# A change to a kernel

A Trainium2 kernel in Tile. Each change is traced through the code before it is run; then its result is given, and at the end why.

## The inputs

From the reference program:

~~~python
D_MODEL = 1024
BATCH = 1
SEQ = 512
DEPTH = 1
D_MIX = D_MODEL
A_WIDTH = D_MIX // 4
A_GROUPS = 4
A_GROUP_DIM = A_WIDTH // A_GROUPS
A_CHUNK = 128
B_WIDTH = D_MIX // 4
B_EXPAND = 64
B_HEADS = B_WIDTH // B_EXPAND
B_KDIM = B_EXPAND
B_VDIM = B_WIDTH // B_HEADS
B_FDIM = B_HEADS * B_KDIM
B_CHUNK = 128
C_WIDTH = D_MIX - A_WIDTH - B_WIDTH
C_HEAD_DIM = 64
C_HEADS = C_WIDTH // C_HEAD_DIM
C_BLOCK = 128
COL_WIDTHS = (A_WIDTH, A_WIDTH, A_WIDTH,
              B_FDIM, B_FDIM, B_WIDTH, B_WIDTH,
              C_WIDTH, C_WIDTH, C_WIDTH, C_WIDTH, C_HEADS)
D_IN = 3 * A_WIDTH + 2 * B_FDIM + 2 * B_WIDTH + 4 * C_WIDTH + C_HEADS
NORM_EPS = 1e-6
F_FLOOR = 1e-30
DEPTH_2 = 2
N_MIXERS = 2
N_LAYERS_A = (DEPTH_2 + 1) // 2
N_LAYERS_B = DEPTH_2 // 2
D_FF = 2752
FFN_HALF = 0.5
ROPE_THETA = 500000.0
ROT_FRAC = 4
Q_BLOCK = 128
EPS = 1e-6
N_MOD = 9
A_HEADS = 16
A_HEAD_DIM = 64
A_KV_DIM = 64
IDX_HEADS = 8
IDX_DIM = 64
TOPK_MAX = 256
A_Q = A_HEADS * A_HEAD_DIM
def setup_inputs(seed=0):
    out = dict(first_inputs(seed))
    for name, value in second_inputs(seed + 1).items():
        if name != "x":
            out[name + "_2"] = value
    return out
def setup_inputs(seed=0):
    import zlib
    import numpy as np
    out = dict(_drawn_inputs(seed))
    spreads = {}
    factors = {'gmlp_ln_g': 6.423,
     'gmlp_ln_b': 28.315,
     'gmlp_b_s': 3.071,
     'hgrn_onorm_g': 3.442,
     'diff_lambda_2': 8.0,
     'diff_subln_2': 33.191}
    for name, (base, spread) in spreads.items():
        noise = np.random.default_rng([zlib.crc32(name.encode()), seed]).standard_normal(out[name].shape)
        drawn = base * np.exp(spread * noise) if base else spread * noise
        out[name] = __import__('jax').numpy.asarray(drawn.astype(out[name].dtype))
    for name, factor in factors.items():
        out[name] = (out[name] * factor).astype(out[name].dtype)
    return out
~~~

## The kernel

This version passes the check below. Parts that the changes do not touch are left out, as marked.

~~~python
import math
from contextlib import ExitStack
import numpy as np
import concourse.bass as bass
import concourse.tile as tile
from concourse import mybir
from concourse._compat import with_exitstack
from concourse.masks import make_identity
F32 = mybir.dt.float32
F32R = mybir.dt.float32r
I32 = mybir.dt.int32
AF = mybir.ActivationFunctionType
OP = mybir.AluOpType
AX = mybir.AxisListType
PSUM = bass.MemoryType.PSUM
DRAM = bass.MemoryType.DRAM
S = 512
NT = 4
D = 1024
KD = 8
DFF = 2752
EPS = 1e-6
BIG = 1.0e30
RAW = 2048
SPL = 1024
MAGIC = 0x5F3759DF
def dram(ap, offset, dims):
    return bass.AP(tensor=ap.tensor, offset=ap.offset + offset, ap=[list(d) for d in dims])
@with_exitstack
def tile_two_blocks(
    ctx: ExitStack,
    tc: tile.TileContext,
    x_in, norm_g, w_in, w_out, ln_g, ln_b, w_s, b_s, hgrn_lb, onorm_g, fox_b_f, final_g,
    c_in, positions, ada_w, ada_b, pre_norm, post_norm, ffn_gate, ffn_up, ffn_down,
    dsa_w_in, dsa_w_out, diff_w_in, diff_w_out, diff_lambda, diff_subln,
    out, stop=None,
):
    nc = tc.nc
    V, A, G, T, SY = nc.vector, nc.scalar, nc.gpsimd, nc.tensor, nc.sync
    consts = ctx.enter_context(tc.tile_pool(name="consts", bufs=1))
    xpool = ctx.enter_context(tc.tile_pool(name="xpool", bufs=1))
    hpool = ctx.enter_context(tc.tile_pool(name="hpool", bufs=1))
    rawp = ctx.enter_context(tc.tile_pool(name="rawp", bufs=3))
    splp = ctx.enter_context(tc.tile_pool(name="splp", bufs=3))
    work = ctx.enter_context(tc.tile_pool(name="work", bufs=2))
    small = ctx.enter_context(tc.tile_pool(name="small", bufs=4))
    modp = ctx.enter_context(tc.tile_pool(name="modp", bufs=2))
    psum = ctx.enter_context(tc.tile_pool(name="psum", bufs=1, space=PSUM))
    drp = ctx.enter_context(tc.tile_pool(name="drp", bufs=1, space=DRAM))
    BANKS = {"g": 4, "s": 2, "t": 1, "o": 1}
    def ps(tag, shape=(128, 512)):
        return psum.tile(list(shape), F32, name=f"ps_{tag}", bufs=BANKS[tag])
    x = xpool.tile([128, NT, D], F32, name="x0", tag="x")
    for i in range(NT):
        SY.dma_start(x[:, i, :], x_in[0, i * 128:(i + 1) * 128, :])
    ident = consts.tile([128, 128], F32, name="ident")
    make_identity(nc, ident)
    ones = consts.tile([128, 128], F32, name="ones")
    V.memset(ones, 1.0)
    def score_mask(pool):
        z = pool.tile([128, 512], F32, name="zmask")
        V.memset(z, 0.0)
        G.affine_select(z[:, 384:512], z[:, 384:512], pattern=[[-1, 128]], compare_op=OP.is_ge,
                        fill=BIG, base=0, channel_multiplier=1)
        return z
    vrow = work.tile([128, 3, 128], F32, name="w4")
    V.memset(vrow, 0.0)
# ... lines 68 to 71 left out
    for l in range(2):
        SY.dma_start(vrow[0:72, 1 + l, :], ada_b[l].rearrange("(k p) -> k p", p=128))
    vps = ps("t", [128, 3, 128])
    for l in range(3):
        T.transpose(vps[:, l, :], vrow[:, l, :], ident)
    vcol = consts.tile([128, 66], F32, name="vcol")
    V.tensor_copy(vcol, vps[:, 0, 0:66])
    bcol = consts.tile([128, 2, 72], F32, name="bcol")
    V.tensor_copy(bcol, vps[:, 1:3, 0:72])
    cond = consts.tile([128, KD], F32, name="cond")
    A.activation(cond, vcol[:, 8:16], AF.Silu)
    def rsqrt_(v, n):
        y = small.tile([128, n], F32, name=f"rs_y{n}")
        t = small.tile([128, n], F32, name=f"rs_t{n}")
        V.tensor_scalar(t.bitcast(I32), v.bitcast(I32), 1, None, op0=OP.arith_shift_right)
        V.tensor_scalar(y.bitcast(I32), t.bitcast(I32), -1, MAGIC, op0=OP.mult, op1=OP.add)
        for _ in range(3):
            V.tensor_tensor(t, y, y, op=OP.mult)
            V.scalar_tensor_tensor(t, t, -0.5, v, op0=OP.mult, op1=OP.mult)
            V.scalar_tensor_tensor(y, t, 1.5, y, op0=OP.add, op1=OP.mult)
        return y
    def rstd_of(ss, n, dim):
        v = small.tile([128, n], F32, name=f"rs_v{n}")
        V.tensor_scalar(v, ss, 1.0 / dim, EPS, op0=OP.mult, op1=OP.add)
        return rsqrt_(v, n)
    def raw_load(src_ap, a, b):
        r = rawp.tile([128, RAW], F32, name="raw")
        rv = r[:, :a * b].rearrange("p (a b) -> p a b", a=a)
        SY.dma_start(rv, src_ap)
        return rv
    def split(view, a, b):
        h = splp.tile([128, SPL], F32R, name="w_hi")
        l = splp.tile([128, SPL], F32R, name="w_lo")
        hv = h[:, :a * b].rearrange("p (a b) -> p a b", a=a)
        lv = l[:, :a * b].rearrange("p (a b) -> p a b", a=a)
        A.activation(hv, view, AF.Copy)
        V.tensor_tensor(lv, view, hv.bitcast(F32), op=OP.subtract)
        return hv, lv
    def slab(w2d, k0, nk, e0, ne):
        e = w2d.shape[-1]
        return dram(w2d, k0 * 128 * e + e0, [[e, 128], [128 * e, nk], [1, ne]])
    def new_h():
        hi = hpool.tile([128, KD, S], F32R, name="h_hi")
        lo = hpool.tile([128, KD, S], F32R, name="h_lo")
        return hi, lo
    def mm3(pt, wh, wl, xh, xl, first, last):
        T.matmul(pt, wh, xh, start=first, stop=False)
        T.matmul(pt, wh, xl, start=False, stop=False)
        T.matmul(pt, wl, xh, start=False, stop=last)
    def proj_t(w2d, e0, ne, h, evac):
        hh, hl = h
        et = 0
        for c0 in range(0, ne, 256):
            n = min(256, ne - c0)
            rv = raw_load(slab(w2d, 0, KD, e0 + c0, n), KD, n)
            for t0 in range(0, n, 128):
                m = min(128, n - t0)
                wh, wl = split(rv[:, :, t0:t0 + m], KD, m)
                pt = ps("g")
                for k in range(KD):
# ... lines 132 to 135 left out
    def proj_n(segs, n, h, evac, kt=KD):
        hh, hl = h
        pts = [ps("g") for _ in range(NT)]
        kr, ks = RAW // n, SPL // n
        for r0 in range(0, kt, kr):
            rk = min(kr, kt - r0)
            r = rawp.tile([128, RAW], F32, name="raw")
            rv = r[:, :rk * n].rearrange("p (a b) -> p a b", a=rk)
            o = 0
            for (w2d, e0, ne) in segs:
                SY.dma_start(rv[:, :, o:o + ne], slab(w2d, r0, rk, e0, ne))
                o += ne
            for s0 in range(0, rk, ks):
                sk = min(ks, rk - s0)
                wh, wl = split(rv[:, s0:s0 + sk, :], sk, n)
                for j in range(sk):
                    k = r0 + s0 + j
                    for i in range(NT):
                        tk = slice(i * 128, (i + 1) * 128)
                        p = pts[i][:, :n]
                        T.matmul(p, hh[:, k, tk], wh[:, j, :], start=k == 0, stop=False)
# ... lines 157 to 162 left out
    def run_bg(n=1):
        for _ in range(n):
            if bg:
                bg.pop(0)()
    mods = {}
    def gemv(layer, c0):
        rv = raw_load(slab(ada_w[layer], 0, KD, c0, 256), KD, 256)
        acc = rv[:, 0, :]
        V.tensor_scalar(acc, acc, cond[:, 0:1], None, op0=OP.mult)
        for k in range(1, KD):
            V.scalar_tensor_tensor(acc, rv[:, k, :], cond[:, k:k + 1], acc, op0=OP.mult, op1=OP.add)
        return acc
    def mod_scale_shift(layer, sub):
        m = mods.setdefault((layer, sub), {})
        def task(kind, qt):
            def go():
                if qt == 0:
                    m[kind] = modp.tile([128, KD], F32, name=f"mod{kind}")
                acc = gemv(layer, (3 * sub + kind) * D + qt * 256)
                dst = m[kind][:, qt * 2:qt * 2 + 2]
                pt = ps("t", [128, 2, 128])
                for j in range(2):
                    T.transpose(pt[:, j, :], acc[:, j * 128:(j + 1) * 128], ident)
                V.tensor_reduce(dst, pt, axis=AX.X, op=OP.add)
                o = (3 * sub + kind) * 8 + qt * 2
                V.tensor_tensor(dst, dst, bcol[:, layer, o:o + 2], op=OP.add)
                if kind == 1:
                    o = 16 + (layer * 3 + sub) * 8 + qt * 2
                    V.scalar_tensor_tensor(dst, dst, 1.0, vcol[:, o:o + 2], op0=OP.add, op1=OP.mult)
            return go
        return [task(kind, qt) for kind in range(2) for qt in range(4)]
    def mod_gate(layer, sub):
        m = mods.setdefault((layer, sub), {})
        def task(qt):
            def go():
                if qt == 0:
                    m["g"] = modp.tile([128, D], F32, name="gp", bufs=1)
                    r = rawp.tile([128, RAW], F32, name="raw")
                    SY.dma_start(r[:, 0:D], dram(ada_b, (layer * 9 + 3 * sub + 2) * D, [[0, 128], [1, D]]))
                    SY.dma_start(r[:, D:2 * D], dram(post_norm, (layer * 3 + sub) * D, [[0, 128], [1, D]]))
                    V.tensor_copy(m["g"], r[:, 0:D])
                    m["post"] = r[:, D:2 * D]
                acc = gemv(layer, (3 * sub + 2) * D + qt * 256)
                pt = ps("t", [128, 256])
                T.matmul(pt, ones, acc, start=True, stop=True)
                c = slice(qt * 256, (qt + 1) * 256)
                gv = m["g"][:, c]
                V.tensor_tensor(gv, pt, gv, op=OP.add)
                V.scalar_tensor_tensor(gv, gv, 1.0 if sub == 1 else 0.5, m["post"][:, c], op0=OP.mult, op1=OP.mult)
            return go
        return [task(qt) for qt in range(4)]
    class Norm:
        def __init__(self, scale, shift):
            self.scale, self.shift = scale, shift
            self.h = None
            self.xn = {}
        def tok(self, i, xn=None):
            ss = small.tile([128, 1], F32, name="ss_x")
            if xn is None:
                xn = work.tile([128, D], F32, name="w4")
            A.activation(xn, x[:, i, :], AF.Square, accum_out=ss)
            r = rstd_of(ss, 1, D)
            V.tensor_scalar(xn, x[:, i, :], r, None, op0=OP.mult)
            if self.h is None:
                self.h = new_h()
            hh, hl = self.h
            for b in range(2):
                pt = ps("to"[b], [128, 4, 128])
                for j in range(4):
                    k = b * 4 + j
                    T.transpose(pt[:, j, :], xn[:, k * 128:(k + 1) * 128], ident)
                for j in range(4):
                    k = b * 4 + j
                    if self.shift is None:
                        V.tensor_scalar(pt[:, j, :], pt[:, j, :], self.scale[:, k:k + 1], None, op0=OP.mult)
                    else:
                        V.tensor_scalar(pt[:, j, :], pt[:, j, :], self.scale[:, k:k + 1],
                                        self.shift[:, k:k + 1], op0=OP.mult, op1=OP.add)
                split_to(hh, hl, (slice(None), slice(b * 4, b * 4 + 4), slice(i * 128, (i + 1) * 128)), pt)
    def split_to(hh, hl, sl, src, copy_eng=None):
        A.activation(hh[sl], src, AF.Copy)
        V.tensor_tensor(hl[sl], src, hh[sl].bitcast(F32), op=OP.subtract)
    def residual_post(i, pa, pb, g):
        ss = small.tile([128, 2], F32, name="ss_y")
        j = work.tile([128, D], F32, name="w4")
        A.activation(j[:, :512], pa, AF.Square, accum_out=ss[:, 0:1])
        A.activation(j[:, 512:], pb, AF.Square, accum_out=ss[:, 1:2])
        s1 = small.tile([128, 1], F32, name="ss_1")
        V.tensor_tensor(s1, ss[:, 0:1], ss[:, 1:2], op=OP.add)
        r = rstd_of(s1, 1, D)
        for hf, p in ((0, pa), (1, pb)):
            c = slice(hf * 512, (hf + 1) * 512)
            V.scalar_tensor_tensor(p, p, r, g[:, c], op0=OP.mult, op1=OP.mult)
            V.tensor_tensor(x[:, i, c], p, x[:, i, c], op=OP.add)
        return j
    def out_proj(w2d, lhs, done, tail):
        rows = w2d.shape[0]
        kt = (rows + 127) // 128
        accs = [[ps(a), ps(b)] for a, b in ("to", "gg", "gg", "ss")]
        def block(i, k, half, wh, wl):
            xh, xl = lhs(k, i)
            for hf in range(2):
                c = slice(hf * 512, (hf + 1) * 512)
                p = accs[i][hf]
                T.matmul(p, xh, wh[:, c], start=k == 0, stop=False)
                if half:
                    T.matmul(p, xl, wl[0:64, c], start=False, stop=k == kt - 1)
                else:
                    T.matmul(p, xh, wl[:, c], start=False, stop=False)
                    T.matmul(p, xl, wh[:, c], start=False, stop=k == kt - 1)
        held = []
        k = 0
        while k < kt:
            half = rows - k * 128 < 128
            nk = 2 if rows - k * 128 >= 256 else 1
            r = rawp.tile([128, RAW], F32, name="raw")
            rv = r[:, :nk * D].rearrange("p (a b) -> p a b", a=nk)
            if half:
                SY.dma_start(rv[0:64, 0, :], w2d[k * 128:k * 128 + 64, :])
                SY.dma_start(rv[64:128, 0, :], w2d[k * 128:k * 128 + 64, :])
            else:
                SY.dma_start(rv, slab(w2d, k, nk, 0, D))
            for j in range(nk):
                wh, wl = split(rv[:, j:j + 1, :], 1, D)
                wh, wl = wh[:, 0, :], wl[:, 0, :]
                if k + j >= kt - tail:
                    held.append((k + j, half, wh, wl))
                else:
                    for i in range(NT):
                        block(i, k + j, half, wh, wl)
            k += nk
        for i in range(NT):
            for (kk, half, wh, wl) in held:
                block(i, kk, half, wh, wl)
            done(i, accs[i][0], accs[i][1])
    W0 = w_in[0]
    bg += mod_scale_shift(0, 0)
# ... lines 300 to 303 left out
    with tc.tile_pool(name="b1", bufs=1) as b1, tc.tile_pool(name="b1w", bufs=2) as b1w:
        zmask = score_mask(b1)
        bfb = b1.tile([128, 8], F32, name="bfb")
        SY.dma_start(bfb, dram(fox_b_f, 0, [[0, 128], [1, 8]]))
        qkT = xpool.tile([128, 8, S], F32, name="qkT", tag="x")
        qT, kT = qkT[:, 0:4, :], qkT[:, 4:8, :]
        proj_t(W0, 1792, 512, h, lambda e, p: A.activation(qT[:, e, :], p, AF.Copy, scale=-0.125))
        proj_t(W0, 2304, 512, h, lambda e, p: A.activation(kT[:, e, :], p, AF.Copy))
        vg = b1.tile([128, NT, 256], F32, name="vg")
        lf = b1.tile([128, NT, 8], F32, name="lf")
        def ev_avfl(i, p):
            A.activation(vg[:, i, :], p[:, 0:256], AF.Gelu_apprx_tanh)
            V.tensor_tensor(lf[:, i, :], p[:, 256:264], bfb, op=OP.add)
        proj_n([(W0, 256, 256), (W0, 3840, 8)], 264, h, ev_avfl)
        vF = b1.tile([128, NT, 512], F32, name="vF", tag="t3")
        proj_n([(W0, 2816, 512)], 512, h, lambda i, p: A.activation(vF[:, i, :], p, AF.Copy))
        az = b1.tile([128, NT, 8], F32, name="az")
        V.tensor_scalar(az, lf, -1.0, None, op0=OP.mult)
        V.tensor_tensor(az, az, lf, op=OP.min)
        A.activation(az, az, AF.Exp)
        A.activation(az, az, AF.Ln, bias=1.0)
        V.tensor_scalar(lf, lf, 0.0, None, op0=OP.min)
        V.tensor_tensor(lf, az, lf, op=OP.subtract)
        nlT = b1w.tile([8, S], F32, name="nlT", tag="s_sb", bufs=4)
        pt = ps("t", [8, S])
# ... lines 329 to 331 left out
        ncT = b1w.tile([8, S], F32, name="ncT", tag="s_sb", bufs=4)
        one8 = b1w.tile([8, S], F32, name="one8", tag="s_sb", bufs=4)
        V.memset(one8, 1.0)
        V.tensor_tensor_scan(ncT, one8, nlT, 0.0, op0=OP.mult, op1=OP.add)
        cq = b1.tile([128, NT, 8], F32, name="cq")
        pt = ps("t", [128, NT, 8])
# ... lines 338 to 340 left out
        c_dr = drp.tile([8, S], F32, name="c_dr")
        pcT = b1w.tile([8, S], F32, name="pcT", tag="s_sb", bufs=4)
        V.tensor_scalar(pcT, ncT, -1.0, None, op0=OP.mult)
        SY.dma_start(c_dr, pcT)
        yc = b1.tile([128, 4, S], F32, name="yc")
        for hd in range(8):
            pr, off = hd // 2, (hd % 2) * 64
            rows = slice(off, off + 64)
            ckb = b1w.tile([128, S], F32, name="ckb", bufs=1)
            cap = c_dr[hd:hd + 1, :]
            SY.dma_start(ckb, dram(cap, 0, [[0, 128], [1, S]]))
            ckd = b1w.tile([128, NT, 128], F32, name="ckd", bufs=1)
            G.tensor_tensor(ckd, ckb.rearrange("p (a b) -> p a b", a=NT),
                            zmask[:, None, 384:512].to_broadcast([128, NT, 128]), op=OP.add)
            PT = b1w.tile([128, NT, S], F32, name="PT", bufs=2)
            for qb in range(NT):
# ... lines 357 to 359 left out
                s = b1w.tile([128, S], F32, name="s_sb", bufs=4)
                mn = small.tile([128, 2], F32, name="mn")
# ... lines 362 to 367 left out
                mx = small.tile([128, 2], F32, name="mx")
                V.tensor_scalar(mx[:, 0:1], m, -1.0, cq[:, qb, hd:hd + 1], op0=OP.mult, op1=OP.add)
                V.tensor_scalar(mx[:, 1:2], mx[:, 0:1], -1.0, cq[:, qb, hd:hd + 1], op0=OP.mult, op1=OP.add)
                sm = small.tile([128, 2], F32, name="sm")
# ... lines 372 to 385 left out
        qH = b1.tile([128, 2, S], F32, name="qH")
        proj_t(W0, 768, 256, h, lambda e, p: A.activation(qH[:, e, :], p, AF.Silu))
        fz = b1.tile([128, 2, S], F32, name="fz")
        kH = b1.tile([128, 2, S], F32, name="kH")
        def ev_f(e, p):
            A.activation(fz[:, e, :], p, AF.Sigmoid)
            A.activation(kH[:, e, :], p, AF.Sigmoid, scale=-1.0)
        proj_t(W0, 1024, 256, h, ev_f)
        vH = b1.tile([128, NT, 256], F32, name="vH")
        proj_n([(W0, 1280, 256)], 256, h, lambda i, p: V.tensor_copy(vH[:, i, :], p))
        lbc = b1.tile([128, 2], F32, name="lbc")
        lbm = b1.tile([128, 2], F32, name="lbm")
# ... lines 398 to 400 left out
        V.tensor_tensor(lbc, lbc, lbm, op=OP.mult)
        V.tensor_tensor(lbc, lbc, lbc, op=OP.subtract)
        V.tensor_scalar(lbc, lbc, 0.0, 1.0 - 1e-6, op0=OP.max, op1=OP.min)
        V.tensor_scalar(lbm, lbc, -1.0, 1.0, op0=OP.mult, op1=OP.add)
        lmask = b1.tile([128, 8, 128], F32, name="lmask")
        it = b1w.tile([128, 128], I32, name="it", bufs=1)
        is_ = b1w.tile([128, 128], I32, name="is_", bufs=1)
        G.iota(it, pattern=[[1, 128]], base=0, channel_multiplier=0)
        G.iota(is_, pattern=[[0, 128]], base=0, channel_multiplier=1)
        V.tensor_tensor(is_, is_, it, op=OP.bitwise_xor)
        xf = b1w.tile([128, 128], F32, name="xf", bufs=1)
# ... lines 412 to 418 left out
        ob = b1.tile([128, 2, S], F32, name="ob")
        for pr in range(2):
# ... lines 421 to 426 left out
            hw = b1.tile([128, 4, S], F32, name="hw", tag="t3")
            b = hw[:, 0, :]
            levs = xpool.tile([128, 8, S], F32, name="levs", tag="x")
# ... lines 430 to 451 left out
            dec = b1w.tile([128, NT], F32, name="dec")
# ... lines 453 to 468 left out
            for n in range(NT):
                c = slice(n * 128, (n + 1) * 128)
                At = []
                for hh_ in range(2):
                    rows = slice(hh_ * 64, hh_ * 64 + 64)
                    tmp = b1w.tile([128, 8, 128], F32, name="tmp", tag="PT")
# ... lines 475 to 481 left out
                    at = b1w.tile([128, 128], F32, name="at", bufs=3)
# ... lines 483 to 497 left out
        bd = b1.tile([128, 128], F32, name="bd")
# ... lines 499 to 501 left out
        og = b1.tile([128, 1], F32, name="og")
        SY.dma_start(og[0:64, :], onorm_g.rearrange("a p -> p a"))
        SY.dma_start(og[64:128, :], onorm_g.rearrange("a p -> p a"))
        for pr in range(2):
            sq = b1w.tile([128, S], F32, name="s_sb", bufs=4)
# ... lines 507 to 509 left out
            v = b1w.tile([128, S], F32, name="s_sb", bufs=4)
# ... lines 511 to 514 left out
        gT = b1.tile([128, 2, S], F32, name="gT")
        proj_t(W0, 0, 256, h, lambda e, p: A.activation(gT[:, e, :], p, AF.Gelu_apprx_tanh))
        lng = b1.tile([128, 256], F32, name="lng", tag="t1a")
        lnb = b1.tile([128, 256], F32, name="lnb", tag="t1b")
        SY.dma_start(lng, dram(ln_g, 0, [[0, 128], [1, 256]]))
        SY.dma_start(lnb, dram(ln_b, 0, [[0, 128], [1, 256]]))
        bsb = b1.tile([128, 2, 128], F32, name="bsb")
        for j in range(2):
            for o in range(2):
                SY.dma_start(bsb[o * 64:(o + 1) * 64, j, :], dram(b_s, (2 * j + o) * 128, [[0, 64], [1, 128]]))
        vgr = vg.rearrange("p n (g c) -> p (n g) c", g=4)
        mu = b1.tile([128, 16], F32, name="mu")
        V.tensor_reduce(mu, vgr, axis=AX.X, op=OP.add)
        V.tensor_scalar(mu, mu, 1.0 / 64, None, op0=OP.mult)
        V.tensor_tensor(vgr, vgr, mu[:, :, None].to_broadcast([128, 16, 64]), op=OP.subtract)
        sqv = work.tile([128, 16, 64], F32, name="w4")
        A.activation(sqv, vgr, AF.Square)
        V.tensor_reduce(mu, sqv, axis=AX.X, op=OP.add)
        rs = rstd_of(mu, 16, 64)
        V.tensor_tensor(vgr, vgr, rs[:, :, None].to_broadcast([128, 16, 64]), op=OP.mult)
        V.tensor_tensor(vg, vg, lng[:, None, :].to_broadcast([128, NT, 256]), op=OP.mult)
        V.tensor_tensor(vg, vg, lnb[:, None, :].to_broadcast([128, NT, 256]), op=OP.add)
        ws = b1w.tile([128, 4, 128], F32, name="ws", tag="s_sb", bufs=4)
# ... lines 538 to 543 left out
        wT = b1w.tile([128, 4, 128], F32, name="wT", tag="s_sb", bufs=4)
        A.activation(wT, wps, AF.Copy)
        ya = b1.tile([128, 2, S], F32, name="ya")
        for j in range(2):
# ... lines 548 to 555 left out
            V.tensor_tensor(ya[:, j, :], ya[:, j, :], gT[:, j, :], op=OP.mult)
        yh, yl = new_h()
        def gate(e, p):
            src = ya[:, e, :] if e < 2 else ob[:, e - 2, :] if e < 4 else yc[:, e - 4, :]
            z = b1w.tile([128, S], F32, name="s_sb", bufs=4)
            A.activation(z, p, AF.Silu)
            V.tensor_tensor(z, z, src, op=OP.mult)
            split_to(yh, yl, (slice(None), e, slice(None)), z)
        proj_t(W0, 512, 256, h, gate)
        proj_t(W0, 1536, 256, h, lambda e, p: gate(2 + e, p))
        proj_t(W0, 3328, 512, h, lambda e, p: gate(4 + e, p))
        run_bg(99)
        x = xpool.tile([128, NT, D], F32, name="x", tag="x")
        for i in range(NT):
            SY.dma_start(x[:, i, :], x_in[0, i * 128:(i + 1) * 128, :])
        fg = b1w.tile([128, D], F32, name="fg", tag="PT")
        SY.dma_start(fg, dram(final_g, 0, [[0, 128], [1, D]]))
        nxt = Norm(mods[0, 0][1], mods[0, 0][0])
        def done1(i, pa, pb):
            for hf, p in ((0, pa), (1, pb)):
                c = slice(hf * 512, (hf + 1) * 512)
                V.tensor_tensor(x[:, i, c], p, x[:, i, c], op=OP.add)
            ss = small.tile([128, 1], F32, name="ss_x")
            j = work.tile([128, D], F32, name="w4")
            A.activation(j, x[:, i, :], AF.Square, accum_out=ss)
            r = rstd_of(ss, 1, D)
            V.scalar_tensor_tensor(x[:, i, :], x[:, i, :], r, fg, op0=OP.mult, op1=OP.mult)
            nxt.tok(i, j)
        out_proj(w_out[0], lambda k, i: (yh[:, k, i * 128:(i + 1) * 128], yl[:, k, i * 128:(i + 1) * 128]),
                 done1, 3)
    def finish():
        for i in range(NT):
            SY.dma_start(out[0, i * 128:(i + 1) * 128, :], x[:, i, :])
    if stop == "b1":
        return finish()
    def ffn(layer, which, nxt_fn, bgt):
        nonlocal nxt
        hh, hl = nxt.h
        bg.extend(bgt)
        wg, wu, wd = ffn_gate[layer, which], ffn_up[layer, which], ffn_down[layer, which]
        with tc.tile_pool(name="act", bufs=1) as actp:
            ah = actp.tile([128, 22, S], F32R, name="ah")
            al = actp.tile([128, 21, S], F32R, name="al")
            def glu(f, pg, pu):
                m = 128 if f < 21 else 64
                w = work.tile([128, S], F32, name="w2")
                A.activation(w[:m], pg, AF.Silu)
                V.tensor_tensor(pu, pu, w[:m], op=OP.mult)
                lo = al[:, f, :] if f < 21 else ah[64:128, f, :]
                A.activation(ah[:m, f, :], pu, AF.Copy)
                V.tensor_tensor(lo, pu, ah[:m, f, :].bitcast(F32), op=OP.subtract)
            def gemm(rv, t0):
                wh, wl = split(rv[:, :, t0:t0 + 128], KD, 128)
                pt = ps("g")
                for k in range(KD):
                    mm3(pt, wh[:, k, :], wl[:, k, :], hh[:, k, :], hl[:, k, :], k == 0, k == KD - 1)
                return pt
            for f0 in range(0, 20, 2):
                c0 = f0 * 128
                rg = raw_load(slab(wg, 0, KD, c0, 256), KD, 256)
                ru = raw_load(slab(wu, 0, KD, c0, 256), KD, 256)
                for t in range(2):
                    pg = gemm(rg, t * 128)
                    pu = gemm(ru, t * 128)
                    glu(f0 + t, pg, pu)
                run_bg(2)
            r = rawp.tile([128, RAW], F32, name="raw")
            rg = r.rearrange("p (a b) -> p a b", a=KD)
            SY.dma_start(rg[:, :, 0:192], slab(wg, 0, KD, 2560, 192))
            SY.dma_start(rg[:, :, 192:256], slab(wu, 0, KD, 2688, 64))
            ru = raw_load(slab(wu, 0, KD, 2560, 128), KD, 128)
            pg = gemm(rg, 0)
            pu = gemm(ru, 0)
            glu(20, pg, pu)
            pt = gemm(rg, 128)
            glu(21, pt[0:64], pt[64:128])
            run_bg(99)
            nxt = nxt_fn()
            g = mods[layer, 0 if which == 0 else 2]["g"]
            def lhs(f, i):
                t = slice(i * 128, (i + 1) * 128)
                return ah[:, f, t], al[:, f, t] if f < 21 else ah[0:64, f, t]
            def done(i, pa, pb):
                j = residual_post(i, pa, pb, g)
                if nxt is not None:
                    nxt.tok(i, j)
                else:
                    SY.dma_start(out[0, i * 128:(i + 1) * 128, :], x[:, i, :])
            out_proj(wd, lhs, done, 3)
    def norm_of(layer, sub):
        return lambda: Norm(mods[layer, sub][1], mods[layer, sub][0])
    ffn(0, 0, norm_of(0, 1), mod_gate(0, 0) + mod_scale_shift(0, 1))
    if stop == "f1":
        return finish()
    cs = consts.tile([128, NT, 16], F32, name="cs")
    sn = consts.tile([128, NT, 16], F32, name="sn")
    def rope_tables():
        pi = small.tile([128, NT], I32, name="pi", bufs=1)
        SY.dma_start(pi, positions.rearrange("a (n p) -> p (a n)", p=128), allow_slow_non_contiguous=True)
        pf = small.tile([128, NT], F32, name="pf", bufs=1)
        V.tensor_copy(pf, pi)
        ang = small.tile([128, NT, 8], F32, name="ang", bufs=1)
        k = small.tile([128, NT, 8], F32, name="ang_k", bufs=1)
# ... lines 659 to 663 left out
        V.tensor_scalar(k, k, rnd, None, op0=OP.subtract)
# ... lines 665 to 675 left out
        V.tensor_tensor(ang, ang, k, op=OP.max)
# ... lines 677 to 679 left out
    def rope(pool, t, i, nh):
        a = pool.tile([128, nh, 16], F32, name="rp_a", bufs=2)
        b = pool.tile([128, nh, 16], F32, name="rp_b", bufs=2)
        c16 = cs[:, i:i + 1, :].to_broadcast([128, nh, 16])
        s0 = sn[:, i:i + 1, 0:8].to_broadcast([128, nh, 8])
        s1 = sn[:, i:i + 1, 8:16].to_broadcast([128, nh, 8])
        V.tensor_tensor(a, t[:, :, 0:16], c16, op=OP.mult)
        V.tensor_tensor(b[:, :, 0:8], t[:, :, 8:16], s0, op=OP.mult)
        V.tensor_tensor(b[:, :, 8:16], t[:, :, 0:8], s1, op=OP.mult)
        V.tensor_tensor(t[:, :, 0:16], a, b, op=OP.add)
    rope_tables()
    def dsa(bgt, nxt_fn):
        nonlocal nxt
        h = nxt.h
        W = dsa_w_in[0]
        bg.extend(bgt)
        with tc.tile_pool(name="ds", bufs=1) as dp, tc.tile_pool(name="dsw", bufs=2) as dw:
            zmask = score_mask(dp)
            onesw = dp.tile([128, S], F32, name="onesw")
            V.memset(onesw, 1.0)
            idn = dp.tile([128, NT, 584], F32, name="idn", tag="t1")
            for c in range(2):
                proj_n([(W, 1152 + 292 * c, 292)], 292, h,
                       lambda i, p, c=c: A.activation(idn[:, i, 292 * c:292 * (c + 1)], p, AF.Copy))
            qiT = dw.tile([128, 4, S], F32, name="qiT", tag="PT")
            kiT = dp.tile([128, S], F32, name="kiT")
            wi = dp.tile([128, NT, 8], F32, name="wi")
            V.tensor_scalar(wi, idn[:, :, 576:584], 8.0 ** -0.5 * 64.0 ** -0.5, None, op0=OP.mult)
            kps = ps("o")
            for i in range(NT):
                iv = idn[:, i, 0:576].rearrange("p (h d) -> p h d", d=64)
                rope(dw, iv, i, 9)
                ki2 = dw.tile([128, 2, 64], F32, name="k2")
# ... lines 713 to 720 left out
            nmask = dp.tile([128, 3, S], F32, name="nmask")
            for qb in range(1, NT):
                n = (qb + 1) * 128
                sc = dw.tile([128, S], F32, name="sc")
                for hd in range(8):
# ... lines 726 to 728 left out
                    rl = dw.tile([128, S], F32, name="rl", tag="s_sb", bufs=4)
# ... lines 730 to 737 left out
                wk = dw.tile([128, S], F32, name="wk")
                m8 = small.tile([128, 8], F32, name="m8")
# ... lines 740 to 746 left out
                ab = dw.tile([128, S], F32, name="ab", bufs=1)
                eq = dw.tile([128, S], F32, name="eq", bufs=1)
                cnt = small.tile([128, 2], F32, name="cnt")
# ... lines 750 to 757 left out
            qn = dp.tile([128, NT, 1152], F32, name="qn")
            for c in range(3):
                proj_n([(W, 384 * c, 384)], 384, h,
                       lambda i, p, c=c: A.activation(qn[:, i, 384 * c:384 * (c + 1)], p, AF.Copy))
            qT = dp.tile([128, 8, S], F32, name="qT", tag="t1")
            kT = dp.tile([128, S], F32, name="kT")
            kps = ps("o")
            for i in range(NT):
                qv = qn[:, i, 0:1088].rearrange("p (h d) -> p h d", d=64)
                rope(dw, qv, i, 17)
                k2 = dw.tile([128, 2, 64], F32, name="k2")
                G.tensor_copy(k2, qv[:, 16:17, :].to_broadcast([128, 2, 64]))
                T.transpose(kps[:, i * 128:(i + 1) * 128], k2.rearrange("p a b -> p (a b)"), ident)
                for b in range(2):
                    pt = ps("t", [128, 4, 128])
                    for j in range(4):
                        T.transpose(pt[:, j, :], qn[:, i, (b * 4 + j) * 128:(b * 4 + j + 1) * 128], ident)
                    A.activation(qT[:, b * 4:b * 4 + 4, i * 128:(i + 1) * 128], pt, AF.Copy, scale=-0.125)
            V.tensor_copy(kT, kps)
            yh, yl = new_h()
            for qb in range(NT):
                n = (qb + 1) * 128
                msk = zmask[:, 384:512] if qb == 0 else nmask[:, qb - 1, :n]
                for g8 in range(2):
                    op_ = ps("o", [128, 4, 128])
                    for par in range(2):
                        rows = slice(par * 64, par * 64 + 64)
                        PT = dw.tile([128, NT, 4, 128], F32, name="PT")
                        for j in range(4):
# ... lines 787 to 789 left out
                            s = dw.tile([128, S], F32, name="s_sb", bufs=4)
                            mn = small.tile([128, 1], F32, name="mn1")
                            V.tensor_tensor_reduce(s[:, :n], sp[:, :n], msk, 1.0, 3.0e38, op0=OP.add, op1=OP.min,
                                                   accum_out=mn)
                            sm = small.tile([128, 2], F32, name="sm")
                            A.activation(s[:, :n], s[:, :n], AF.Exp, bias=mn, scale=-1.0, accum_out=sm[:, 0:1])
                            V.reciprocal(sm[:, 1:2], sm[:, 0:1])
                            G.tensor_scalar(s[:, :n], s[:, :n], sm[:, 1:2], None, op0=OP.mult)
# ... lines 798 to 800 left out
                            if j % 2:
                                A.activation(PT[:, :qb + 1, j, :], pt[:, :qb + 1, :], AF.Copy)
                            else:
                                V.tensor_copy(PT[:, :qb + 1, j, :], pt[:, :qb + 1, :])
                        for kb in range(qb + 1):
                            T.matmul(op_[rows], qn[:, kb, 1088:1152], PT[:, kb, :, :], start=kb == 0, stop=kb == qb)
                    split_to(yh, yl, (slice(None), slice(g8 * 4, g8 * 4 + 4), slice(qb * 128, n)), op_)
            run_bg(99)
            nxt = nxt_fn()
            g = mods[0, 1]["g"]
            def done(i, pa, pb):
                j = residual_post(i, pa, pb, g)
                nxt.tok(i, j)
            out_proj(dsa_w_out[0],
                     lambda k, i: (yh[:, k, i * 128:(i + 1) * 128], yl[:, k, i * 128:(i + 1) * 128]), done, 3)
    dsa(mod_gate(0, 1) + mod_scale_shift(0, 2), norm_of(0, 2))
    if stop == "dsa":
        return finish()
    ffn(0, 1, norm_of(1, 0), mod_gate(0, 2) + mod_scale_shift(1, 0))
    if stop == "f2":
        return finish()
    ffn(1, 0, norm_of(1, 1), mod_gate(1, 0) + mod_scale_shift(1, 1))
    if stop == "f3":
        return finish()
    def diff(bgt, nxt_fn):
        nonlocal nxt
        h = nxt.h
        W = diff_w_in[0]
        bg.extend(bgt)
        lam_init = 0.8 - 0.6 * math.exp(-0.3 * 1)
        with tc.tile_pool(name="df", bufs=1) as dp, tc.tile_pool(name="dfw", bufs=2) as dw:
            zmask = score_mask(dp)
            lam = dp.tile([128, 4, 64], F32, name="lam")
            SY.dma_start(lam, dram(diff_lambda, 0, [[0, 128], [64, 4], [1, 64]]))
            lv = dp.tile([128, 4], F32, name="lv")
            V.tensor_tensor(lam[:, 0, :], lam[:, 0, :], lam[:, 1, :], op=OP.mult)
# ... lines 837 to 841 left out
            sub = dp.tile([128, 128], F32, name="sub")
            SY.dma_start(sub, dram(diff_subln, 0, [[0, 128], [1, 128]]))
            V.tensor_scalar(sub, sub, 1.0 - lam_init, None, op0=OP.mult)
            qT = dp.tile([128, 8, S], F32, name="qT")
            kT = dp.tile([128, 8, S], F32, name="kT")
            vN = dp.tile([128, NT, D], F32, name="vN")
            for dst, base, scl in ((qT, 0, -0.125), (kT, 1024, 1.0)):
                for c in range(2):
                    nat = dw.tile([128, NT, 512], F32, name="nat")
                    def ev(i, p, nat=nat, dst=dst, c=c, scl=scl):
                        A.activation(nat[:, i, :], p, AF.Copy)
                        rope(dw, nat[:, i, :].rearrange("p (h d) -> p h d", d=64), i, 8)
                        pt = ps("t", [128, 4, 128])
                        for j in range(4):
                            T.transpose(pt[:, j, :], nat[:, i, j * 128:(j + 1) * 128], ident)
                        A.activation(dst[:, c * 4:c * 4 + 4, i * 128:(i + 1) * 128], pt, AF.Copy, scale=scl)
                    proj_n([(W, base + 512 * c, 512)], 512, h, ev)
            for c in range(2):
                proj_n([(W, 2048 + 512 * c, 512)], 512, h,
                       lambda i, p, c=c: V.tensor_copy(vN[:, i, 512 * c:512 * (c + 1)], p))
            yh, yl = new_h()
            for qb in range(NT):
                n = (qb + 1) * 128
                msk = zmask[:, 384 - qb * 128:512]
                for hg in range(2):
                    op_ = ps("o", [128, 4, 128])
                    for j in range(4):
                        hd = hg * 4 + j
                        rows = slice((hd % 2) * 64, (hd % 2) * 64 + 64)
                        sm = small.tile([128, 4], F32, name="sm4")
                        es = []
                        for c in range(2):
# ... lines 874 to 876 left out
                            s = dw.tile([128, S], F32, name="s_sb", bufs=4)
                            mn = small.tile([128, 1], F32, name="mn1")
                            V.tensor_tensor_reduce(s[:, :n], sp[:, :n], msk, 1.0, 3.0e38, op0=OP.add, op1=OP.min,
                                                   accum_out=mn)
                            A.activation(s[:, :n], s[:, :n], AF.Exp, bias=mn, scale=-1.0, accum_out=sm[:, c:c + 1])
                            es.append(s)
                        V.reciprocal(sm[:, 2:4], sm[:, 0:2])
# ... lines 884 to 890 left out
                        AT = dw.tile([128, NT, 128], F32, name="AT")
# ... lines 892 to 895 left out
                    sq = dw.tile([128, 4, 128], F32, name="sq")
                    A.activation(sq, op_, AF.Square)
                    ss = small.tile([128, 4], F32, name="ss4")
                    V.tensor_reduce(ss, sq, axis=AX.X, op=OP.add)
                    r = rstd_of(ss, 4, 128)
                    on = dw.tile([128, 4, 128], F32, name="on")
                    V.tensor_tensor(on, op_, r[:, :, None].to_broadcast([128, 4, 128]), op=OP.mult)
                    G.tensor_tensor(on, on, sub[:, None, :].to_broadcast([128, 4, 128]), op=OP.mult)
                    pt = ps("t", [128, 4, 128])
                    for j in range(4):
                        T.transpose(pt[:, j, :], on[:, j, :], ident)
                    split_to(yh, yl, (slice(None), slice(hg * 4, hg * 4 + 4), slice(qb * 128, n)), pt)
            run_bg(99)
            nxt = nxt_fn()
            g = mods[1, 1]["g"]
            def done(i, pa, pb):
                j = residual_post(i, pa, pb, g)
                nxt.tok(i, j)
            out_proj(diff_w_out[0],
                     lambda k, i: (yh[:, k, i * 128:(i + 1) * 128], yl[:, k, i * 128:(i + 1) * 128]), done, 3)
    diff(mod_gate(1, 1) + mod_scale_shift(1, 2), norm_of(1, 2))
    if stop == "diff":
        return finish()
    ffn(1, 1, lambda: None, mod_gate(1, 2))
_INS = ['x', 'norm_g', 'w_in', 'w_out', 'gmlp_ln_g', 'gmlp_ln_b', 'gmlp_w_s', 'gmlp_b_s', 'hgrn_lb',
        'hgrn_onorm_g', 'fox_b_f', 'final_norm_g', 'c_2', 'positions_2', 'ada_w_2', 'ada_b_2', 'pre_norm_2',
        'post_norm_2', 'ffn_w_gate_2', 'ffn_w_up_2', 'ffn_w_down_2', 'dsa_w_in_2', 'dsa_w_out_2', 'diff_w_in_2',
        'diff_w_out_2', 'diff_lambda_2', 'diff_subln_2']
_OUTS = [((1, 512, 1024), 'float32')]
def kernel(**inputs):
# ... lines 926 to 929 left out
    for name in _INS:
        a = np.ascontiguousarray(inputs[name])
        arrays[f"in_{name}_dram"] = a
        args.append(nc.dram_tensor(f"in_{name}_dram", a.shape, mybir.dt.from_np(a.dtype), kind="ExternalInput").ap())
    for i, (shape, dtype) in enumerate(_OUTS):
        dt = mybir.dt.from_np(np.dtype(dtype))
        args.append(nc.dram_tensor(f"out_{i}_dram", shape, dt, kind="ExternalOutput").ap())
    with tile.TileContext(nc) as tc:
        tile_two_blocks(tc, *args)
    r = run_bass_kernel_spmd(nc, [arrays], core_ids=[0])
    return r.results[0]["out_0_dram"]
~~~

## The check

Each version is built for the chip and then run in the instruction-level simulator with its race detector on. The run must end, and the outputs must be finite and agree with the reference within bounds. A version can fail by a data race, a semaphore race, a deadlock, NaN or inf, wrong values, a read of memory that it has not written, or a refusal by the build. The simulator fills memory that was never written with NaN and refuses most reads of bytes that still belong to an earlier tile. Tile gives a tile its slot at its first write; tiles of one tag take their slots in the order in which the code first writes them, while other ready work may be reordered; a deadlock over slots is found when the kernel is built. The race detector takes semaphore waits and drains, with what follows from them, as order. Queue order serves between TensorE's matmuls and transposes, except in the row-tile case below; on another engine it does not order a compute instruction's write after an earlier compute instruction's read, whatever the distance. It also counts as data races, when nothing orders them, two engines on one PSUM bank and 32-partition quadrant, reads included; two matmuls from different row tiles of one tiling mode into one bank and quadrant; and two Pool instructions in which different Q7 cores both read or both write the same 16 partitions, the cores being counted from each operand's start partition. A wait on an engine's compute instruction covers its earlier compute instructions. Most reads of SBUF or PSUM bytes last written under another tensor's name are refused, padding included.

## Change 1, to the kernel above

~~~diff
--- before.py
+++ after.py
@@ -40,8 +40,8 @@
     consts = ctx.enter_context(tc.tile_pool(name="consts", bufs=1))
     xpool = ctx.enter_context(tc.tile_pool(name="xpool", bufs=1))
     hpool = ctx.enter_context(tc.tile_pool(name="hpool", bufs=1))
-    rawp = ctx.enter_context(tc.tile_pool(name="rawp", bufs=3))
-    splp = ctx.enter_context(tc.tile_pool(name="splp", bufs=3))
+    rawp = ctx.enter_context(tc.tile_pool(name="rawp", bufs=2))
+    splp = ctx.enter_context(tc.tile_pool(name="splp", bufs=4))
     work = ctx.enter_context(tc.tile_pool(name="work", bufs=2))
     small = ctx.enter_context(tc.tile_pool(name="small", bufs=4))
     modp = ctx.enter_context(tc.tile_pool(name="modp", bufs=2))
@@ -80,20 +80,30 @@
     V.tensor_copy(bcol, vps[:, 1:3, 0:72])
     cond = consts.tile([128, KD], F32, name="cond")
     A.activation(cond, vcol[:, 8:16], AF.Silu)
-    def rsqrt_(v, n):
-        y = small.tile([128, n], F32, name=f"rs_y{n}")
-        t = small.tile([128, n], F32, name=f"rs_t{n}")
+    def guess(v, y, t):
         V.tensor_scalar(t.bitcast(I32), v.bitcast(I32), 1, None, op0=OP.arith_shift_right)
         V.tensor_scalar(y.bitcast(I32), t.bitcast(I32), -1, MAGIC, op0=OP.mult, op1=OP.add)
+    def rsqrt_m8(v):
+        y = small.tile([128, 1], F32, name="r1_y")
+        t = small.tile([128, 4], F32, name="r1_t")
+        guess(v, y, t[:, 0:1])
+        V.tensor_scalar(t[:, 1:2], v, 0.25, None, op0=OP.mult)
+        V.tensor_scalar(t[:, 2:3], v, 0.0625, None, op0=OP.mult)
+        for w in (v, t[:, 1:2], t[:, 2:3]):
+            V.scalar_tensor_tensor(t[:, 3:4], y, w, y, op0=OP.mult, op1=OP.mult)
+            V.scalar_tensor_tensor(y, t[:, 3:4], -3.0, y, op0=OP.add, op1=OP.mult)
+        return y
+    def rstd_of(ss, n, dim):
+        v = small.tile([128, n], F32, name=f"rs_v{n}", bufs=2)
+        y = small.tile([128, n], F32, name=f"rs_y{n}", bufs=2)
+        t = small.tile([128, n], F32, name=f"rs_t{n}", bufs=2)
+        V.tensor_scalar(v, ss, 1.0 / dim, EPS, op0=OP.mult, op1=OP.add)
+        guess(v, y, t)
         for _ in range(3):
             V.tensor_tensor(t, y, y, op=OP.mult)
             V.scalar_tensor_tensor(t, t, -0.5, v, op0=OP.mult, op1=OP.mult)
             V.scalar_tensor_tensor(y, t, 1.5, y, op0=OP.add, op1=OP.mult)
         return y
-    def rstd_of(ss, n, dim):
-        v = small.tile([128, n], F32, name=f"rs_v{n}")
-        V.tensor_scalar(v, ss, 1.0 / dim, EPS, op0=OP.mult, op1=OP.add)
-        return rsqrt_(v, n)
     def raw_load(src_ap, a, b):
         r = rawp.tile([128, RAW], F32, name="raw")
         rv = r[:, :a * b].rearrange("p (a b) -> p a b", a=a)
@@ -197,18 +207,17 @@
             def go():
                 if qt == 0:
                     m["g"] = modp.tile([128, D], F32, name="gp", bufs=1)
-                    r = rawp.tile([128, RAW], F32, name="raw")
-                    SY.dma_start(r[:, 0:D], dram(ada_b, (layer * 9 + 3 * sub + 2) * D, [[0, 128], [1, D]]))
-                    SY.dma_start(r[:, D:2 * D], dram(post_norm, (layer * 3 + sub) * D, [[0, 128], [1, D]]))
-                    V.tensor_copy(m["g"], r[:, 0:D])
-                    m["post"] = r[:, D:2 * D]
+                    rv = raw_load(dram(ada_b, (layer * 9 + 3 * sub + 2) * D, [[0, 128], [D, 1], [1, D]]), 1, D)
+                    V.tensor_copy(m["g"], rv[:, 0, :])
                 acc = gemv(layer, (3 * sub + 2) * D + qt * 256)
                 pt = ps("t", [128, 256])
                 T.matmul(pt, ones, acc, start=True, stop=True)
-                c = slice(qt * 256, (qt + 1) * 256)
-                gv = m["g"][:, c]
+                gv = m["g"][:, qt * 256:(qt + 1) * 256]
                 V.tensor_tensor(gv, pt, gv, op=OP.add)
-                V.scalar_tensor_tensor(gv, gv, 1.0 if sub == 1 else 0.5, m["post"][:, c], op0=OP.mult, op1=OP.mult)
+                if qt == 3:
+                    rv = raw_load(dram(post_norm, (layer * 3 + sub) * D, [[0, 128], [D, 1], [1, D]]), 1, D)
+                    V.scalar_tensor_tensor(m["g"], m["g"], -0.125 if sub == 1 else -0.0625, rv[:, 0, :],
+                                           op0=OP.mult, op1=OP.mult)
             return go
         return [task(qt) for qt in range(4)]
     class Norm:
@@ -221,8 +230,9 @@
             if xn is None:
                 xn = work.tile([128, D], F32, name="w4")
             A.activation(xn, x[:, i, :], AF.Square, accum_out=ss)
-            r = rstd_of(ss, 1, D)
-            V.tensor_scalar(xn, x[:, i, :], r, None, op0=OP.mult)
+            V.tensor_scalar(ss, ss, 1.0 / D, EPS, op0=OP.mult, op1=OP.add)
+            r = rsqrt_m8(ss)
+            V.tensor_scalar(xn, x[:, i, :], r, -0.125, op0=OP.mult, op1=OP.mult)
             if self.h is None:
                 self.h = new_h()
             hh, hl = self.h
@@ -233,11 +243,8 @@
                     T.transpose(pt[:, j, :], xn[:, k * 128:(k + 1) * 128], ident)
                 for j in range(4):
                     k = b * 4 + j
-                    if self.shift is None:
-                        V.tensor_scalar(pt[:, j, :], pt[:, j, :], self.scale[:, k:k + 1], None, op0=OP.mult)
-                    else:
-                        V.tensor_scalar(pt[:, j, :], pt[:, j, :], self.scale[:, k:k + 1],
-                                        self.shift[:, k:k + 1], op0=OP.mult, op1=OP.add)
+                    A.activation(pt[:, j, :], pt[:, j, :], AF.Identity, scale=self.scale[:, k:k + 1],
+                                 bias=0.0 if self.shift is None else self.shift[:, k:k + 1])
                 split_to(hh, hl, (slice(None), slice(b * 4, b * 4 + 4), slice(i * 128, (i + 1) * 128)), pt)
     def split_to(hh, hl, sl, src, copy_eng=None):
         A.activation(hh[sl], src, AF.Copy)
@@ -247,9 +254,10 @@
         j = work.tile([128, D], F32, name="w4")
         A.activation(j[:, :512], pa, AF.Square, accum_out=ss[:, 0:1])
         A.activation(j[:, 512:], pb, AF.Square, accum_out=ss[:, 1:2])
-        s1 = small.tile([128, 1], F32, name="ss_1")
-        V.tensor_tensor(s1, ss[:, 0:1], ss[:, 1:2], op=OP.add)
-        r = rstd_of(s1, 1, D)
+        v = small.tile([128, 2], F32, name="v_y")
+        V.tensor_scalar(v[:, 0:1], ss[:, 0:1], 1.0 / D, EPS, op0=OP.mult, op1=OP.add)
+        V.scalar_tensor_tensor(v[:, 1:2], ss[:, 1:2], 1.0 / D, v[:, 0:1], op0=OP.mult, op1=OP.add)
+        r = rsqrt_m8(v[:, 1:2])
         for hf, p in ((0, pa), (1, pb)):
             c = slice(hf * 512, (hf + 1) * 512)
             V.scalar_tensor_tensor(p, p, r, g[:, c], op0=OP.mult, op1=OP.mult)
@@ -578,11 +586,13 @@
             ss = small.tile([128, 1], F32, name="ss_x")
             j = work.tile([128, D], F32, name="w4")
             A.activation(j, x[:, i, :], AF.Square, accum_out=ss)
-            r = rstd_of(ss, 1, D)
-            V.scalar_tensor_tensor(x[:, i, :], x[:, i, :], r, fg, op0=OP.mult, op1=OP.mult)
+            V.tensor_scalar(ss, ss, 1.0 / D, EPS, op0=OP.mult, op1=OP.add)
+            r = rsqrt_m8(ss)
+            V.tensor_scalar(x[:, i, :], x[:, i, :], r, -0.125, op0=OP.mult, op1=OP.mult)
+            V.tensor_tensor(x[:, i, :], x[:, i, :], fg, op=OP.mult)
             nxt.tok(i, j)
         out_proj(w_out[0], lambda k, i: (yh[:, k, i * 128:(i + 1) * 128], yl[:, k, i * 128:(i + 1) * 128]),
-                 done1, 3)
+                 done1, 4)
     def finish():
         for i in range(NT):
             SY.dma_start(out[0, i * 128:(i + 1) * 128, :], x[:, i, :])
@@ -641,7 +651,7 @@
                     nxt.tok(i, j)
                 else:
                     SY.dma_start(out[0, i * 128:(i + 1) * 128, :], x[:, i, :])
-            out_proj(wd, lhs, done, 3)
+            out_proj(wd, lhs, done, 4)
     def norm_of(layer, sub):
         return lambda: Norm(mods[layer, sub][1], mods[layer, sub][0])
     ffn(0, 0, norm_of(0, 1), mod_gate(0, 0) + mod_scale_shift(0, 1))
@@ -812,7 +822,7 @@
                 j = residual_post(i, pa, pb, g)
                 nxt.tok(i, j)
             out_proj(dsa_w_out[0],
-                     lambda k, i: (yh[:, k, i * 128:(i + 1) * 128], yl[:, k, i * 128:(i + 1) * 128]), done, 3)
+                     lambda k, i: (yh[:, k, i * 128:(i + 1) * 128], yl[:, k, i * 128:(i + 1) * 128]), done, 4)
     dsa(mod_gate(0, 1) + mod_scale_shift(0, 2), norm_of(0, 2))
     if stop == "dsa":
         return finish()
@@ -912,7 +922,7 @@
                 j = residual_post(i, pa, pb, g)
                 nxt.tok(i, j)
             out_proj(diff_w_out[0],
-                     lambda k, i: (yh[:, k, i * 128:(i + 1) * 128], yl[:, k, i * 128:(i + 1) * 128]), done, 3)
+                     lambda k, i: (yh[:, k, i * 128:(i + 1) * 128], yl[:, k, i * 128:(i + 1) * 128]), done, 4)
     diff(mod_gate(1, 1) + mod_scale_shift(1, 2), norm_of(1, 2))
     if stop == "diff":
         return finish()
~~~

### Trace

1. Hunks in diff order.
 - Pools: `rawp` 3→2 bufs (tag `raw`, 8 KiB each); `splp` 3→4 bufs (tags `w_hi`, `w_lo`, 4 KiB each).
 - `rsqrt_` is removed. `guess`, `rsqrt_m8` (small tags `r1_y`, `r1_t`) and a merged `rstd_of` with bufs=2 are added.
 - `mod_gate`: `ada_b` row and `post_norm` row become two separate raw loads; the factor is now applied once at `qt == 3`, negative.
 - `Norm.tok`: `rsqrt_m8` with -0.125; the scale/shift on PSUM tags `t`/`o` moves from VectorE to ScalarE.
 - `residual_post`: tag `v_y` replaces `ss_1`; it uses `rsqrt_m8`.
 - `done1`: one fused op becomes two.
 - Four `out_proj` calls: tail 3→4.

2. Space. `raw` gives back 8192 B. `w_hi` and `w_lo` each take 1024·4 = 4096 B more, so the sum is zero. In `small`, the width-1 `rs_*` tags and `ss_1` go and `r1_y`, `r1_t`, `v_y` come. The width-4 and width-16 `rs_*` tags halve. The small pool does not grow.

3. Raw slots in ffn. Can two slots starve? In the f0=0 trip, `rg` and `ru` take both. Their readers are the splits inside the four `gemm` calls, all before `run_bg(2)`. Task qt=0 of `mod_gate` loads `ada_b` into a slot, `V.tensor_copy(m["g"], rv[:, 0, :])` ends it, and gemv takes the next. A middle trip (f0=8) has `rg`, `ru`, then one raw per scale/shift task, each ended by its transposes. The ffn tail has `r` and `ru`, both read before `run_bg(99)`. No trip needs a third live raw.

4. The old code kept `m["post"]` in a raw slot across four tasks, and with two slots that would block `ru`. The new code loads `post_norm` only at `qt == 3`, after `T.matmul(pt, ones, acc, ...)`, and reads it at once. If a caller held one raw around a task, the post load would wait for acc's slot. Acc is ended by that matmul, which does not depend on the post load, so no cycle closes. The call sites in proj_t and proj_n are partly left out; one caller raw plus one task raw still fits.

5. Shapes of these loads. `[[0, 128], [D, 1], [1, D]]` is 128×1×1024, and `r[:, :a * b]` with a=1, b=1024 gives the same. The last row offsets are (1·9+3·2+2)·1024 = 17·1024 in an 18·1024 tensor, and (3+2)·1024 in 6·1024. Only columns 0..1023 of the tile are written, and only those are read.

6. Held weights. `w_out[0]` has 1024 rows, kt=8. Trips k=0, 2 split weights 0..3, and `block` runs for all four i. k=4, 6 are held: weights 4, 5, 6, 7, four slots each of `w_hi` and `w_lo`. For ffn_down, rows=2752 and kt=22. The k=18 trip holds 18 and 19. At k=20 the remaining rows are 192, so nk=1 and half is false. At k=21 there are 64, half. Held: 18, 19, 20, 21, again four. No split is made inside the `done` calls, and the last `block(3, ...)` ends all four. `start=k == 0` always runs unheld.

7. Can `done(0)` block over hpool? In b1, dsa and diff, `nxt.tok(0)` calls `new_h`, whose slot is yh's, and yh is still read by `block(1..3)`. The writes of h wait for those matmuls. Their weights are already split and their accumulators were allocated at k=0, so nothing in them waits for tok. Tok(1)'s transposes wait for the `t` bank until tok(0) has written h, but the blocks for i=2 and 3 are ready work that can be scheduled ahead. Their operands remain yh, yl and the four held slots; the longer tail adds no edge from a block to tok. In ffn, lhs is `ah`/`al`, so that wait does not exist.

8. Arithmetic of `rsqrt_m8`. Let N(y)=y(1.5−0.5vy²), so y(vy²−3) = −2N(y). Trip one, w=v: y = −2N. Trip two, w=v/4: wy² = v·N², result (−2)(−2)N₂ = 4N₂. Trip three, w=v/16: result −8N₃. Thus y ≈ −8/√v after the same three refinements as before. Column use: `t[:, 0:1]` by guess, 1 and 2 by the two multiplies, 3 in the loop before each read; no unwritten column is read.

9. Consumers. Tok multiplies by r and then -0.125, giving +1/√v. `done1` does the same and then multiplies by `fg`. In `residual_post`, r = −8/√v and g carries -0.125 for sub 1 and -0.0625 otherwise, that is −1/8 times the old 1.0 and 0.5. `m["g"]` is read only through `residual_post`. `V.tensor_tensor(gv, pt, gv, op=OP.add)` has run on all four quarters before the scaling at `qt == 3`, and `run_bg(99)` precedes every read of g. Signs and factors agree.

10. Variance. `v[:, 0:1]` = ss0/D+EPS, and `v[:, 1:2]` = ss1/D + that. EPS enters once. Elsewhere `ss` is rewritten in place after the accumulator output, and `x` is already updated. Are [128,1] slices legal as `w`? They are fp32 SBUF pointer scalars on VectorE, with start partition 0 as for y, so the quadrant condition in the Trainium skill's VectorE page does not arise.

11. ScalarE in place on PSUM: `A.activation(pt[:, j, :], pt[:, j, :], AF.Identity, scale=..., bias=...)`. The Trainium skill's PSUM page lets ScalarE read PSUM and write 4-byte dtypes there; pt is F32. Scale and bias are per-partition SBUF pointers, which the ScalarE page allows. With no shift the bias is the constant 0.0. Value: scale·x+shift, as before.

12. Bank conflict in that pt? Four TensorE transposes write the bank, ScalarE rewrites it, then `split_to` reads by ScalarE and by VectorE. All are Tile accesses to one tile, and Tile serializes accesses by two engines within a bank, the ScalarE write against the VectorE subtract included. The move removes one engine switch and adds none unordered.

13. Small slots. Per token there are two `r1_y`/`r1_t` (residual and tok), with four bufs. Each ends at a multiply that does not wait for h: r in `residual_post` at the second half, r in tok at the xn multiply. Width-4 `rs_*` with bufs=2 in diff ends at the `on` multiply. No cycle is seen.

14. Removed name: no printed line still calls `rsqrt_`. `rstd_of` remains for `rstd_of(mu, 16, 64)` and `rstd_of(ss, 4, 128)`. Lines 511 to 514, beside an HGRN norm, are left out and cannot be checked.

15. Weighing. Space is even, two raw slots suffice because post_norm is loaded late, four held weights match four slots, and the −8 factor cancels at all three consumers. The riskiest new access is the fourth held weight together with two raw slots; `bufs=4` on `splp` and the load under `if qt == 3` close it. The forecast is a pass, with the residual risk in unprinted uses of `rsqrt_` and in scheduling.

Verdict before the run: it passes the check (chance of passing: 84 in 100).

### Result

The version passed the check.

## Why change 1 passed

A near version deadlocked:

~~~text
DeadlockException: Deadlock detected!
Tile raw_3358 (needed by I-3359, InstDMACopy from kernel.py::110) is waiting for a slot of tag 'raw' (without tag= or offset=, a tile's tag is its name) of pool 'rawp' (bufs=2); all of that tag's slots are held by raw_3324, raw_3356.
If the tiles on a line above must be live at the same time, raise bufs= for their tag or give some of them another tag.
  line 948, in kernel: with tile.TileContext(nc) as tc:
~~~

From that version to this one:

~~~diff
--- before.py
+++ after.py
@@ -208,16 +208,15 @@
                 if qt == 0:
                     m["g"] = modp.tile([128, D], F32, name="gp", bufs=1)
-                    r = rawp.tile([128, RAW], F32, name="raw")
-                    SY.dma_start(r[:, 0:D], dram(ada_b, (layer * 9 + 3 * sub + 2) * D, [[0, 128], [1, D]]))
-                    SY.dma_start(r[:, D:2 * D], dram(post_norm, (layer * 3 + sub) * D, [[0, 128], [1, D]]))
-                    V.tensor_copy(m["g"], r[:, 0:D])
-                    m["post"] = r[:, D:2 * D]
+                    rv = raw_load(dram(ada_b, (layer * 9 + 3 * sub + 2) * D, [[0, 128], [D, 1], [1, D]]), 1, D)
+                    V.tensor_copy(m["g"], rv[:, 0, :])
                 acc = gemv(layer, (3 * sub + 2) * D + qt * 256)
                 pt = ps("t", [128, 256])
                 T.matmul(pt, ones, acc, start=True, stop=True)
-                c = slice(qt * 256, (qt + 1) * 256)
-                gv = m["g"][:, c]
+                gv = m["g"][:, qt * 256:(qt + 1) * 256]
                 V.tensor_tensor(gv, pt, gv, op=OP.add)
-                V.scalar_tensor_tensor(gv, gv, -0.125 if sub == 1 else -0.0625, m["post"][:, c], op0=OP.mult, op1=OP.mult)
+                if qt == 3:
+                    rv = raw_load(dram(post_norm, (layer * 3 + sub) * D, [[0, 128], [D, 1], [1, D]]), 1, D)
+                    V.scalar_tensor_tensor(m["g"], m["g"], -0.125 if sub == 1 else -0.0625, rv[:, 0, :],
+                                           op0=OP.mult, op1=OP.mult)
             return go
         return [task(qt) for qt in range(4)]
~~~

The easiest place to break was `rawp`, cut to `bufs=2` while `ffn` needs both slots in every trip: `rg` and `ru` are both loaded before the gemms and read through to the second `t`.

In the near version the qt=0 task put the `post_norm` row in the same raw tile as the `ada_b` row and kept it as `m["post"]` until the qt=3 task. `run_bg(2)` ends the first trip after qt=0 and qt=1, so the next trip starts with one slot held. `rg` takes the other and `ru` has none. `rg` ends at a split that the code places after `ru`'s first split, and `m["post"]` ends in a task whose own raw load comes after `ru`. That is the cycle.

The message shows it: `raw_3358` waits, and `raw_3324` and `raw_3356` hold both slots. These are likely `ru`, the kept row and `rg`; the message gives no such names.

The passing version ends the `ada_b` tile at `V.tensor_copy(m["g"], rv[:, 0, :])` and loads `post_norm` under `if qt == 3`, reading it at once. No raw tile outlives its task. The deciding rule is Tile's: tiles of one tag get slots in code order, and a slot frees only after its last reader.

The trace in hindsight. Step 4 decided it: `m["post"]` kept in a raw slot across four tasks "would block `ru`" with two slots, which is what the near run reports. Step 3 counts two live tiles per `ffn` trip. Recounted: 12 background tasks, two per trip; held weights 18 to 21 of 22; factors −2, 4, −8. Step 7 leans on ready blocks being scheduled ahead. Step 4's proj call sites and step 14's lines 511 to 514 were left out. The pass settles those doubts for the build and the simulator only; a chip run is not run.

To carry over. When a pool loses a buffer, list the tiles of its tag that stay live across interleaved background tasks, and check that the callers' own tiles, taken in code order, still fit beside them.
